# A change to a kernel

A Trainium2 kernel in Tile. Each change is traced through the code before it is run; then its result is given, and at the end why.

## The inputs

From the reference program:

~~~python
D_MODEL = 1024
BATCH = 1
SEQ = 1024
DEPTH = 1
CHUNK = 64
Q_BLOCK = 128
POOL_WIDTH = D_MODEL // 2
POOL_WINDOWS = (2, 4, 8, 16)
N_POOL_GROUPS = len(POOL_WINDOWS)
POOL_GROUP = POOL_WIDTH // N_POOL_GROUPS
SB_HEAD_DIM = 64
SB_HEADS = (D_MODEL // 2) // SB_HEAD_DIM
SB_WIDTH = SB_HEADS * SB_HEAD_DIM
IN_WIDTH = POOL_WIDTH + 3 * SB_WIDTH
N_BRANCHES = 2
D_FF = 4 * D_MODEL
RMS_EPS = 1e-6
kernel_name = "hybrid_pool_stickbreak_block"
_drawn_inputs = setup_inputs
def setup_inputs(seed: int = 0) -> dict:
    key = jax.random.key(seed)
    ks = jax.random.split(key, 20)
    f32 = jnp.float32
    nrm = lambda k, shape, fan_in: jax.random.normal(k, shape, f32) * (fan_in ** -0.5)
    gain = lambda k, n: 1.0 + 0.02 * jax.random.normal(k, (n,), f32)
    return {
        "x": jax.random.normal(ks[0], (BATCH, SEQ, D_MODEL), f32),
        "g_pre_mix": gain(ks[1], D_MODEL),
        "w_in": nrm(ks[2], (D_MODEL, IN_WIDTH), D_MODEL),
        "w_pool_mix": nrm(ks[3], (N_POOL_GROUPS, POOL_GROUP, POOL_GROUP), POOL_GROUP),
        "pool_scale": gain(ks[4], POOL_WIDTH),
        "w_br_pool": nrm(ks[5], (POOL_WIDTH, D_MODEL), POOL_WIDTH),
        "w_br_sb": nrm(ks[6], (SB_WIDTH, D_MODEL), SB_WIDTH),
        "w_gate": nrm(ks[7], (D_MODEL, N_BRANCHES * D_MODEL), D_MODEL),
        "b_gate": 0.01 * jax.random.normal(ks[8], (N_BRANCHES * D_MODEL,), f32),
        "w_out": nrm(ks[9], (D_MODEL, D_MODEL), D_MODEL),
        "g_post_mix": gain(ks[10], D_MODEL),
        "g_pre_mlp": gain(ks[11], D_MODEL),
        "w_up": nrm(ks[12], (D_MODEL, D_FF), D_MODEL),
        "w_down": nrm(ks[13], (D_FF, D_MODEL), D_FF),
        "g_post_mlp": gain(ks[14], D_MODEL),
    }
def setup_inputs(seed=0):
    import zlib
    import numpy as np
    out = dict(_drawn_inputs(seed))
    spreads = {}
    factors = {'g_pre_mix': 3.071,
     'pool_scale': 13.29,
     'b_gate': 23.428,
     'g_post_mix': 10.557,
     'g_pre_mlp': 37.414,
     'g_post_mlp': 60.537}
    for name, (base, spread) in spreads.items():
        noise = np.random.default_rng([zlib.crc32(name.encode()), seed]).standard_normal(out[name].shape)
        drawn = base * np.exp(spread * noise) if base else spread * noise
        out[name] = __import__('jax').numpy.asarray(drawn.astype(out[name].dtype))
    for name, factor in factors.items():
        out[name] = (out[name] * factor).astype(out[name].dtype)
    return out
~~~

## The kernel

This version passes the check below. Parts that the changes do not touch are left out, as marked.

~~~python
import concourse.bass as bass
import concourse.tile as tile
from concourse import mybir
F32 = mybir.dt.float32
F32R = mybir.dt.float32r
BF16 = mybir.dt.bfloat16
AF = mybir.ActivationFunctionType
ALU = mybir.AluOpType
PSUM = bass.MemoryType.PSUM
DRAM = bass.MemoryType.DRAM
P = 128
H = 512
NK = 8
EPS = 1e-6
TABLES = "natural_log_exp_and_others"
N_U, N_QK, N_V, N_G, N_BR, N_OUT, N_UP, N_DN = 4, 8, 4, 16, 8, 8, 32, 32
O_U = 0
O_QK = O_U + N_U
O_V = O_QK + N_QK
O_G = O_V + N_V
O_BR = O_G + N_G
O_OUT = O_BR + N_BR
O_UP = O_OUT + N_OUT
O_DN = O_UP + N_UP
N_W = O_DN + N_DN
V_PRE_MIX, V_POST_MIX, V_PRE_MLP, V_POST_MLP, V_PSC, V_BG, N_VEC = 0, 8, 16, 24, 32, 36, 52
class Block:
    def __init__(self, tc, x, w, wmix, vec, eye, eyeb, maskb, rcnt, out):
        self.tc, self.nc = tc, tc.nc
        self.x, self.w, self.wmix, self.vec, self.out = x, w, wmix, vec, out
        self.consts = (eye, eyeb, maskb, rcnt)
        self.sched = []
        self.next_prep = 0
        self.prepped = {}
        self.side, self.side_at, self.steps = None, None, 0
    def prep(self, key, g):
        nc = self.nc
        raw = self.wp.tile([P, 1024], F32, name="wraw", tag="wraw", bufs=2)
        nc.sync.dma_start(raw, self.w[g])
        hi = self.wp.tile([P, 1024], F32R, name="whi", tag="whi", bufs=3)
        lo = self.wp.tile([P, 1024], F32R, name="wlo", tag="wlo", bufs=3)
        nc.scalar.copy(hi, raw)
        nc.vector.tensor_sub(lo, raw, hi.bitcast(F32))
        self.prepped[key] = (hi, lo)
    def weights(self, key, ahead=1):
        i = self.order_at[key]
        while self.next_prep <= min(i + ahead, len(self.order) - 1):
            k, g = self.order[self.next_prep]
            self.prep(k, g)
            self.next_prep += 1
        return self.prepped[key]
    def set_order(self, order):
        self.order = order
        self.order_at = {k: i for i, (k, _) in enumerate(order)}
        assert len(self.order_at) == len(order)
    def mm3(self, ps, terms, first=True, last=True):
        nc = self.nc
        n = len(terms)
        for i, (wh, wl, rh, rl) in enumerate(terms):
            nc.tensor.matmul(ps, wh, rh, start=first and i == 0, stop=False)
            nc.tensor.matmul(ps, wh, rl, start=False, stop=False)
            nc.tensor.matmul(ps, wl, rh, start=False, stop=last and i == n - 1)
    def dense_steps(self, ps, wt, rhs, c0=0, cn=H):
        wh, wl = wt
        rh, rl = rhs
        for k in range(NK):
            a, b, c = slice(k * P, k * P + P), slice(c0, c0 + cn), (k == 0, k == NK - 1)
            self.mm3(ps, [(wh[:, a], wl[:, a], rh[:, k, b], rl[:, k, b])], *c)
            self.tick()
            yield
    def dense(self, ps, wt, rhs, c0=0, cn=H):
        for _ in self.dense_steps(ps, wt, rhs, c0, cn):
            pass
    def beside(self, gen):
        self.side, self.steps = gen, 0
        self.side_at = next(gen, None)
    def tick(self):
        self.steps += 1
        while self.side_at is not None and self.steps >= self.side_at:
            self.side_at = next(self.side, None)
    def finish_side(self):
        while self.side_at is not None:
            self.side_at = next(self.side, None)
    def rstd(self, ms, pool, tmp, n=H, bufs=2, out=None):
        nc = self.nc
        y = out if out is not None else pool.tile([P, H], F32, name="ny", tag="ny", bufs=bufs)[:, :n]
        b = pool.tile([P, H], F32, name="nb", tag=tmp[0], bufs=tmp[1])[:, :n]
        if self.table_inst is not None:
            with self.tc.issue_after(self.table_inst):
                nc.scalar.activation(y, ms, AF.Ln, bias=self.eps)
        else:
            nc.scalar.activation(y, ms, AF.Ln, bias=self.eps)
        nc.scalar.activation(y, y, AF.Exp, scale=-0.5)
        nc.vector.scalar_tensor_tensor(out=b, in0=ms, scalar=EPS, in1=y, op0=ALU.add, op1=ALU.mult)
        nc.vector.tensor_mul(b, b, y)
        nc.vector.scalar_tensor_tensor(out=y, in0=b, scalar=-3.0, in1=y, op0=ALU.add, op1=ALU.mult)
        return y
    def split_gain(self, src, gain, r, hi, lo, pool):
        nc = self.nc
        n = src.shape[-1]
        f = pool.tile([P, H], F32, name="nf", tag="nf", bufs=4)[:, :n]
        nc.vector.scalar_tensor_tensor(out=f, in0=src, scalar=gain, in1=r, op0=ALU.mult, op1=ALU.mult)
        nc.scalar.copy(hi, f)
        nc.vector.tensor_sub(lo, f, hi.bitcast(F32))
    def build(self):
        tc, nc = self.tc, self.nc
        self.table_inst = None
        order = [(("u", g), O_U + g) for g in (0, 1, 2, 3)]
# ... lines 109 to 129 left out
        order += [(("out", hf, e), O_OUT + e) for hf in range(2) for e in range(8)]
        for c in range(4):
            if c == 0:
                order += [(("up", c, f, hf), O_UP + 8 * c + f) for hf in range(2) for f in range(8)]
            else:
                order += [(("up", c, f), O_UP + 8 * c + f) for f in range(8)]
            if c == 3:
                order += [(("dn", c, e, hf), O_DN + 8 * c + e) for hf in range(2) for e in range(8)]
# ... lines 138 to 140 left out
        cp = tc.alloc_tile_pool(name="const", bufs=1, side="left")
        self.wp = tc.alloc_tile_pool(name="weights", bufs=1, side="left")
        self.big = tc.alloc_tile_pool(name="big", bufs=1, side="left")
        dp = tc.alloc_tile_pool(name="scratch", bufs=1, space=DRAM)
        self.gscr = [dp.tile([P, 1024], F32, name=f"gscr{i}") for i in range(16)]
        self.yscr = [dp.tile([P, 1024], F32, name=f"yscr{i}") for i in range(4)]
        self.xscr = [[dp.tile([P, H], F32, name=f"xscr{h}_{e}") for e in range(8)] for h in range(2)]
        nc.scalar.preload_act_table_set(TABLES)
        self.ones = cp.tile([P, P], F32, name="ones")
        nc.vector.memset(self.ones, 1.0 / 1024.0)
        self.one1 = cp.tile([P, 1], F32, name="one1")
        nc.vector.memset(self.one1, 1.0)
        self.eps = cp.tile([P, 1], F32, name="eps")
        nc.vector.memset(self.eps, EPS)
        self.vt = cp.tile([P, N_VEC], F32, name="vt")
        nc.gpsimd.dma_start(self.vt, self.vec)
        self.gn = cp.tile([P, 32], F32, name="gn")
        nc.vector.tensor_scalar(out=self.gn, in0=self.vt[:, 0:32], scalar1=-0.5, scalar2=None, op0=ALU.mult)
        self.eye = cp.tile([P, P], F32, name="eye")
        self.eyeb = cp.tile([P, P], BF16, name="eyeb")
        self.maskb = cp.tile([P, P], BF16, name="maskb")
        self.rcnt = cp.tile([P, 16], F32, name="rcnt")
        self.rp = tc.alloc_tile_pool(name="row", bufs=1, side="left")
        self.rb = [self.rp.tile([P, H], F32, name=f"rb{h}") for h in range(2)]
        self.rcol = cp.tile([P, NK], F32, name="rcol")
        self.dps = tc.alloc_tile_pool(name="att_d", bufs=2, space=PSUM)
        self.zps = tc.alloc_tile_pool(name="att_z", bufs=1, space=PSUM)
# ... lines 168 to 171 left out
        for p in (self.big, self.wp, cp, dp):
            p.release()
    def phase_in(self):
        tc, nc = self.tc, self.nc
        pa = tc.alloc_tile_pool(name="in_a", bufs=1, side="right")
        xs = [pa.tile([P, NK, H], F32, name=f"x{h}") for h in range(2)]
        def load(h, k):
            nc.sync.dma_start(xs[h][:, k : k + 2, :], self.x[h][:, k : k + 2, :])
        load(0, 0)
        self.weights(("u", 0), 0)
        load(0, 2)
        self.weights(("u", 1), 0)
        load(0, 4)
        load(0, 6)
        self.weights(("u", 2), 0)
        for k in range(0, NK, 2):
            load(1, k)
# ... lines 189 to 192 left out
        for h in range(2):
            hi = self.big.tile([P, NK, H], F32R, name=f"hT_hi{h}", tag=f"big_hi{h}")
            lo = self.big.tile([P, NK, H], F32R, name=f"hT_lo{h}", tag=f"big_lo{h}")
            self.hT.append((hi, lo))
            acc = pa.tile([P, H], F32, name="acc", bufs=2)
# ... lines 198 to 205 left out
            for k in range(NK):
                sq = pa.tile([P, H], F32, name="sq", bufs=3) if k else acc
                nc.scalar.activation(sq, xs[h][:, k, :], AF.Square)
                if k:
                    nc.gpsimd.tensor_add(acc, acc, sq)
        def stats(h):
            ms = self.zps.tile([P, H], F32, name="ms", tag="at", bufs=1)
            nc.tensor.matmul(ms, self.ones, accs[h], start=True, stop=True)
            self.rstd(ms, pa, ("sq", 3), out=self.rb[h])
            rt = self.zps.tile([P, H], F32, name="rt", tag="at", bufs=1)
            for j in range(4):
                nc.tensor.transpose(rt[:, j * P : j * P + P], self.rb[h][:, j * P : j * P + P], self.eye)
            nc.vector.tensor_copy(
                self.rcol[:, 4 * h : 4 * h + 4].rearrange("p (j o) -> p j o", o=1),
                rt.rearrange("p (j o) -> p j o", o=P)[:, :, 0:1],
            )
        z0 = self.zps.tile([P, 1024], F32, name="zu0", tag="z", bufs=2)
        z1 = self.zps.tile([P, 1024], F32, name="zu1", tag="z", bufs=2)
        d2 = [self.dps.tile([P, H], F32, name="du", tag="d") for _ in range(2)]
# ... lines 225 to 231 left out
        def stats_side():
            yield 2
            stats(0)
            yield 14
            stats(1)
        pb = None
# ... lines 238 to 244 left out
        kw = dict(side="right", reuse_waits="tile")
        self.op = tc.alloc_tile_pool(name="oT", bufs=1, **kw)
        self.qp = tc.alloc_tile_pool(name="qk", bufs=1, **kw)
        self.vp = tc.alloc_tile_pool(name="v", bufs=1, **kw)
        pb = tc.alloc_tile_pool(name="in_b", bufs=1, **kw)
        self.sp = pb
        self.qk, self.v = {}, {}
        def u_out(g, ps):
            if g not in us:
                us[g] = pb.tile([P, 1024], F32, name="u", tag="u", bufs=2)
            for h, d in ps:
                nc.vector.tensor_mul(us[g][:, h * H : h * H + H], d, self.rb[h])
        wm = pb.tile([P, 4, P], F32, name="wm", tag="win", bufs=2)
        nc.gpsimd.dma_start(wm, self.wmix)
        wmh = pb.tile([P, 4, P], F32R, name="wmh")
        wml = pb.tile([P, 4, P], F32R, name="wml")
        nc.scalar.copy(wmh, wm)
        nc.vector.tensor_sub(wml, wm, wmh.bitcast(F32))
        def pool_group(g):
            u = us[g]
            cur = u
            for i in range(g + 1):
                sh = 1 << i
                nxt = pb.tile([P, 1024], F32, name="win", tag="win", bufs=2)
                nc.vector.tensor_add(nxt[:, sh:], cur[:, sh:], cur[:, : 1024 - sh])
                nc.scalar.copy(nxt[:, :sh], cur[:, :sh])
                cur = nxt
            w = 1 << (g + 1)
            nc.vector.scalar_tensor_tensor(
                out=cur[:, w:], in0=cur[:, w:], scalar=1.0 / w, in1=u[:, w:], op0=ALU.mult, op1=ALU.subtract
            )
            nc.vector.tensor_mul(cur[:, :w], cur[:, :w], self.rcnt[:, :w])
            nc.vector.tensor_sub(cur[:, :w], cur[:, :w], u[:, :w])
            return cur
        def pool_mix(g, cur):
            for h in range(2):
                c = slice(h * H, h * H + H)
                ph = pb.tile([P, H], F32R, name="ph")
                pq = pb.tile([P, H], F32R, name="pq")
                nc.scalar.copy(ph, cur[:, c])
                nc.vector.tensor_sub(pq, cur[:, c], ph.bitcast(F32))
                d = self.zps.tile([P, H], F32, name="dm", tag="o", bufs=1)
                self.mm3(d, [(wmh[:, g, :], wml[:, g, :], ph, pq)])
                nc.scalar.activation(cur[:, c], d, AF.Copy, scale=self.vt[:, V_PSC + g : V_PSC + g + 1])
            nc.gpsimd.dma_start(self.yscr[g], cur)
        u_out(2, list(enumerate(dst[2])))
        pooled = pool_group(2)
        for h in range(2):
            d = self.dps.tile([P, H], F32, name="du", tag="d")
# ... lines 294 to 306 left out
        for _ in range(6):
# ... lines 308 to 310 left out
        for _ in range(10):
# ... lines 312 to 315 left out
    def run(self, gen):
        for _ in gen:
            pass
    def job_qk(self, kind, p, h):
        nc = self.nc
        d = self.dps.tile([P, H], F32, name="dqk", tag="d")
        if (kind, p) not in self.qk:
            self.qk[(kind, p)] = [
                self.qp.tile([P, 1024], F32R, name=f"{kind}{2 * p + i}", tag=kind, bufs=3) for i in range(2)
            ]
        ts = self.qk[(kind, p)]
        yield from self.dense_steps(d, self.weights((kind, p)), self.hT[h])
        sc = 0.125 if kind == "q" else 1.0
        c = slice(h * H, h * H + H)
        s = self.sp.tile([P, H], F32, name="qs", tag="gs", bufs=2)
# ... lines 331 to 335 left out
        if kind == "q" and h == 1:
            sw = []
            for i in range(2):
                s = self.qp.tile([P, 1024], F32R, name=f"qs{2 * p + i}", tag="qs", bufs=3)
# ... lines 340 to 343 left out
    def job_v(self, grp):
        nc = self.nc
        w = [self.weights(("v", grp, j), 1 - j) for j in range(2)]
        for t in (7, 6, 5, 4, 3, 2, 1, 0):
            d = self.dps.tile([P, H], F32, name="dv", tag="d")
# ... lines 349 to 358 left out
            v = self.vp.tile([P, 4, P], F32R, name=f"v{grp}_{t}", tag="v", bufs=12)
# ... lines 360 to 366 left out
    def job_gate(self, i, h):
        nc = self.nc
        d = self.dps.tile([P, H], F32, name="dg", tag="d")
        yield from self.dense_steps(d, self.weights(("g", i)), self.hT[h])
        s = self.sp.tile([P, H], F32, name="gs", tag="gs", bufs=2)
        nc.vector.tensor_mul(s, d, self.rb[h])
        nc.gpsimd.dma_start(self.gscr[i][:, h * H : h * H + H], s)
    def fillers(self, h):
        out = []
        for f in self.fill[h]:
            if f[0] == "v":
                out.append((16, self.vg) if f[1] == 0 else (32, self.job_v(f[1])))
            elif f[0] == "g":
                out += [(8, self.job_gate(f[1], hf)) for hf in range(2)]
            else:
                out += [(8, self.job_qk(f[0], f[1], hf)) for hf in range(2)]
        return out
    def att_scores(self, h, i):
        nc = self.nc
        p, j = h // 2, h % 2
        q, qs, k = self.qk[("q", p)][j], self.qk[("qs", p)][j], self.qk[("k", p)][j]
        w = (i + 1) * P
        z = self.zps.tile([P, 1024], F32, name="z", tag="z", bufs=2)
        pieces = [(0, max(256, min(H, w)))]
# ... lines 391 to 399 left out
        tl = self.tp.tile([P, 1024], F32, name="T", tag="T", bufs=4)
        t, zz = tl[:, :w], z[:, :w]
        nc.scalar.activation(t, zz, AF.Abs)
        nc.scalar.activation(t, t, AF.Exp, scale=-1.0)
# ... lines 404 to 410 left out
    def att_out(self, h, g, a):
        nc = self.nc
        o = self.zps.tile([P, 256], F32, name="o", tag="o", bufs=1)
        hd = (h % 4) * P
        for m in range(g + 1):
            diag = m == g
            at = self.zps.tile([P, H], F32, name="at", tag="at", bufs=1)
            hi = self.tp.tile([P, H], F32R, name="ahi", tag="ahi", bufs=2)
            lo = self.tp.tile([P, H], F32R, name="alo", tag="alo", bufs=2)
            for b, (s, tt) in enumerate(((2 * m + 1, 0), (2 * m + 1, 1), (2 * m, 0), (2 * m, 1))):
                if diag and b == 0:
                    continue
                nc.tensor.transpose(at[:, b * P : b * P + P], a[tt][:, s * P : s * P + P], self.eye)
            self.pump(self.w_out)
            c0 = P if diag else 0
            if diag:
                nc.gpsimd.memset(hi[:, 0:P].bitcast(F32), 0.0)
                nc.gpsimd.memset(lo[:, 0:P].bitcast(F32), 0.0)
            nc.scalar.copy(hi[:, c0:], at[:, c0:])
            nc.vector.tensor_sub(lo[:, c0:], at[:, c0:], hi[:, c0:].bitcast(F32))
            for s, c in ((2 * m + 1, 0), (2 * m, 256)):
                v = self.v[(h // 4, s)].rearrange("p h x -> p (h x)")[:, hd : hd + P]
                nc.tensor.matmul(o, v, hi[:, c : c + 256], start=m == 0 and c == 0, stop=False)
                nc.tensor.matmul(o, v, lo[:, c : c + 256], start=False, stop=diag and c == 256)
        b = 64 * (h % 2)
        u = self.sp.tile([P, 256], F32, name="ou", tag="ou", bufs=1)
        nc.scalar.copy(u[64:128, :], o[64:128, :])
        nc.vector.tensor_add(self.oT[h // 2][b : b + 64, g * 256 : g * 256 + 256], o[0:64, :], u[64:128, :])
    def pump(self, share):
        self.credit += share
        while self.credit >= 1.0 and self.queue:
            self.credit -= 1.0
            self.advance()
        if not self.queue:
            self.credit = 0.0
    def advance(self):
        if next(self.queue[0], self) is self:
            self.queue.pop(0)
    def phase_attention(self):
        tc = self.tc
        self.oT = [self.op.tile([P, 1024], F32, name=f"oT{p}") for p in range(4)]
        kw = dict(side="right", reuse_waits="tile")
        self.tp = tc.alloc_tile_pool(name="att", bufs=1, **kw)
        self.sp = tc.alloc_tile_pool(name="att_s", bufs=1, **kw)
        self.credit, self.queue = 0.0, []
        self.w_out = 2.0
        prev = None
        for h in range(8):
            while self.queue:
                self.advance()
            fl = self.fillers(h)
            n = sum(a for a, _ in fl)
            self.queue = [g for _, g in fl]
            w_in = max(0.0, (n - 10 * self.w_out) / 36.0)
            for g in (3, 2, 1, 0):
                a = []
                for i in (2 * g, 2 * g + 1):
                    a.append(self.att_scores(h, i))
                    self.pump(w_in * (i + 1))
                if prev is not None:
                    while prev[0] == 0 and self.queue and (0, 0) not in self.v:
                        self.advance()
                    while prev[0] == 4 and self.queue and (1, 0) not in self.v:
                        self.advance()
                    self.att_out(*prev)
                prev = (h, g, a)
        while self.queue:
            self.advance()
        self.queue = [g for _, g in self.fillers(8)]
        for _ in range(8):
            self.advance()
        self.w_out = 8.0
        self.att_out(*prev)
        while self.queue:
            self.advance()
        for p in (self.sp, self.tp, self.vp, self.qp, self.zps, self.dps, self.rp):
            p.release()
    def phase_post(self):
        tc, nc = self.tc, self.nc
        pp = tc.alloc_tile_pool(name="post", bufs=1, side="right", reuse_waits="tile")
        self.ps = tc.alloc_tile_pool(name="ps", bufs=7, space=PSUM, reuse_waits="tile")
        oh, ol, yh, yl = [], [], [], []
        for g in range(4):
            r = pp.tile([P, 1024], F32, name="yr", tag="gate", bufs=4)
            nc.sync.dma_start(r, self.yscr[g])
            yh.append(pp.tile([P, 1024], F32R, name=f"yh{g}"))
            yl.append(pp.tile([P, 1024], F32R, name=f"yl{g}"))
            nc.scalar.copy(yh[g], r)
            nc.vector.tensor_sub(yl[g], r, yh[g].bitcast(F32))
        for p in range(4):
            oh.append(pp.tile([P, 1024], F32R, name=f"oh{p}"))
            ol.append(pp.tile([P, 1024], F32R, name=f"ol{p}"))
            nc.scalar.copy(oh[p], self.oT[p])
            nc.vector.tensor_sub(ol[p], self.oT[p], oh[p].bitcast(F32))
        mg = []
        for h in range(2):
            hi = self.big.tile([P, NK, H], F32R, name=f"mg_hi{h}", tag=f"big_hi{h}")
            lo = self.big.tile([P, NK, H], F32R, name=f"mg_lo{h}", tag=f"big_lo{h}")
            mg.append((hi, lo))
        after = self.last_exp
        for e in range(8):
            gates = []
            for i in (e, 8 + e):
                gt = pp.tile([P, 1024], F32, name="gate", tag="gate", bufs=4)
# ... lines 515 to 517 left out
                gates.append(gt)
            wh, wl = self.weights(("br", e))
            for h in range(2):
                c = slice(h * H, h * H + H)
                ts = []
                for b, (xh, xl) in enumerate(((yh, yl), (oh, ol))):
                    d = self.ps.tile([P, H], F32, name="dbr", tag="d")
                    k0 = 4 * b
                    self.mm3(
                        d,
                        [
                            (wh[:, (k0 + k) * P : (k0 + k + 1) * P], wl[:, (k0 + k) * P : (k0 + k + 1) * P],
                             xh[k][:, c], xl[k][:, c])
                            for k in range(4)
                        ],
                    )
                    t = pp.tile([P, H], F32, name=f"t{b}", bufs=2)
                    nc.vector.tensor_mul(t, gates[b][:, c], d)
                    ts.append(t)
                nc.vector.tensor_add(ts[0], ts[0], ts[1])
                hi, lo = mg[h]
                nc.scalar.copy(hi[:, e, :], ts[0])
                nc.vector.tensor_sub(lo[:, e, :], ts[0], hi[:, e, :].bitcast(F32))
# ... lines 541 to 544 left out
        self.hp = tc.alloc_tile_pool(name="h2", bufs=1, side="right", reuse_waits="tile")
        ch = tc.alloc_tile_pool(name="chain", bufs=1, side="right", reuse_waits="tile")
        self.h2 = []
        for h in range(2):
            mix = []
            acc = ch.tile([P, H], F32, name="acc", bufs=1)
            def mix_out(e, d):
                m = ch.tile([P, H], F32, name="mix", tag="mix", bufs=12)
                nc.scalar.copy(m, d)
                sq = ch.tile([P, H], F32, name="sq", tag="nf", bufs=4) if e else acc
                nc.scalar.activation(sq, d, AF.Square)
                if e:
                    nc.vector.tensor_add(acc, acc, sq)
                mix.append(m)
            for e in range(8):
                d = self.ps.tile([P, H], F32, name="do", tag="d")
                for k, _ in enumerate(self.dense_steps(d, self.weights(("out", h, e)), mg[h])):
                    if k == 3 and e:
                        mix_out(e - 1, prev)
                prev = d
            mix_out(7, prev)
            self.finish_side()
            hi = self.hp.tile([P, NK, H], F32R, name=f"h2_hi{h}", tag=f"h2_hi{h}")
            lo = self.hp.tile([P, NK, H], F32R, name=f"h2_lo{h}", tag=f"h2_lo{h}")
            self.h2.append((hi, lo))
            self.beside(self.chain(ch, h, mix, acc, hi, lo))
        self.ch = ch
    def chain(self, ch, h, mix, acc, hi, lo):
        nc = self.nc
        yield 4
        ms = self.ps.tile([P, H], F32, name="ms", tag="ms", bufs=1)
        nc.tensor.matmul(ms, self.ones, acc, start=True, stop=True)
        r = self.rstd(ms, ch, ("nf", 4))
        acc2 = ch.tile([P, H], F32, name="acc2", bufs=1)
        for e in range(8):
            yield 8 + 3 * e
            xr = ch.tile([P, H], F32, name="xr", bufs=2)
            nc.sync.dma_start(xr, self.x[h][:, e, :])
            m = mix[e]
            nc.vector.scalar_tensor_tensor(
                out=m, in0=m, scalar=self.gn[:, V_POST_MIX + e : V_POST_MIX + e + 1], in1=r,
                op0=ALU.mult, op1=ALU.mult,
            )
            nc.vector.tensor_add(m, m, xr)
            nc.gpsimd.dma_start(self.xscr[h][e], m)
            sq = ch.tile([P, H], F32, name="sq", tag="nf", bufs=4) if e else acc2
            nc.scalar.activation(sq, m, AF.Square)
            if e:
                nc.vector.tensor_add(acc2, acc2, sq)
        yield 38
        ms = self.ps.tile([P, H], F32, name="ms", tag="ms", bufs=1)
        nc.tensor.matmul(ms, self.ones, acc2, start=True, stop=True)
        r = self.rstd(ms, ch, ("nf", 4))
        for e in range(8):
            yield 42 + 2 * e
            self.split_gain(mix[e], self.gn[:, V_PRE_MLP + e : V_PRE_MLP + e + 1], r, hi[:, e, :], lo[:, e, :], ch)
    def phase_mlp(self):
        tc, nc = self.tc, self.nc
        mp = None
        def up(c, f, h, wt, aT):
            d = self.ps.tile([P, H], F32, name="du", tag="d")
            self.dense(d, wt, self.h2[h])
            r = (
                mp.tile([P, H], F32, name="r", tag="r", bufs=3)
                if mp is not None
                else self.ch.tile([P, H], F32, name="r", tag="nf", bufs=4)
            )
            hi, lo = aT[h]
            nc.scalar.activation(r, d, AF.Relu)
            nc.scalar.activation(hi[:, f, :], r, AF.Square)
            nc.vector.tensor_mul(r, r, r)
            nc.vector.tensor_sub(lo[:, f, :], r, hi[:, f, :].bitcast(F32))
        def down(c, e, h, wt, aT):
            d = self.ps.tile([P, H], F32, name="dd", tag="d")
            self.dense(d, wt, aT[h])
            if c == 0:
                nc.scalar.copy(ff[h][e], d)
            else:
                nc.vector.tensor_add(ff[h][e], ff[h][e], d)
        for c in range(4):
            aT = []
            for h in range(2):
                aT.append((
                    self.big.tile([P, NK, H], F32R, name=f"a_hi{h}", tag=f"big_hi{h}"),
                    self.big.tile([P, NK, H], F32R, name=f"a_lo{h}", tag=f"big_lo{h}"),
                ))
            if c == 0:
                for h in range(2):
                    for f in range(8):
                        up(c, f, h, self.weights(("up", c, f, h)), aT)
                    if h == 0:
                        self.finish_side()
                        self.ch.release()
                        mp = tc.alloc_tile_pool(name="mlp", bufs=1, side="right", reuse_waits="tile")
                        ff = [[mp.tile([P, H], F32, name=f"ff{i}_{e}") for e in range(8)] for i in range(2)]
# ... lines 640 to 651 left out
            for h in range(2):
                t = self.hp.tile([P, NK, H], F32, name=f"x1_{h}", tag=f"h2_hi{h}")
# ... lines 654 to 656 left out
            for h in range(2):
                acc = mp.tile([P, H], F32, name="acc", bufs=1)
                for e in range(8):
                    down(c, e, h, self.weights(("dn", c, e, h)), aT)
                    sq = mp.tile([P, H], F32, name="sq", tag="r", bufs=3) if e else acc
                    nc.scalar.activation(sq, ff[h][e], AF.Square)
                    if e:
                        nc.vector.tensor_add(acc, acc, sq)
                ms = self.ps.tile([P, H], F32, name="ms", tag="ms", bufs=1)
                nc.tensor.matmul(ms, self.ones, acc, start=True, stop=True)
                r = self.rstd(ms, mp, ("r", 3), bufs=1)
                for e in range(8):
                    t = ff[h][e]
# ... lines 670 to 673 left out
                    nc.vector.tensor_add(t, t, x1[h][:, e, :])
                    (nc.sync, nc.gpsimd)[e % 2].dma_start(self.out[h, e], t)
# ... lines 676 to 682 left out
    def tiles(w, n):
        k, e = w.shape
        return w.reshape(k // P, P, e // n, n).transpose(2, 1, 0, 3).reshape(e // n, P, -1)
# ... lines 686 to 689 left out
    br = np.concatenate([tiles(a["w_br_pool"], P), tiles(a["w_br_sb"], P)], 2)
    dn = np.concatenate([tiles(a["w_down"][c * 1024 : (c + 1) * 1024], P) for c in range(4)], 0)
# ... lines 692 to 695 left out
    vec = np.concatenate([a[n].reshape(-1, P).T for n in names], 1)
# ... lines 697 to 705 left out
def kernel(**inputs):
# ... lines 707 to 710 left out
    args = {
        n: nc.dram_tensor(n, t.shape, mybir.dt.from_np(t.dtype), kind="ExternalInput").ap() for n, t in arrays.items()
    }
    args["out"] = nc.dram_tensor("out", (2, 8, P, H), F32, kind="ExternalOutput").ap()
# ... lines 715 to 719 left out
~~~

## The check

Each version is built for the chip and then run in the instruction-level simulator with its race detector on. The run must end, and the outputs must be finite and agree with the reference within bounds. A version can fail by a data race, a semaphore race, a deadlock, NaN or inf, wrong values, a read of memory that it has not written, or a refusal by the build. The simulator fills memory that was never written with NaN and refuses most reads of bytes that still belong to an earlier tile. Tile gives a tile its slot at its first write; tiles of one tag take their slots in the order in which the code first writes them, while other ready work may be reordered; a deadlock over slots is found when the kernel is built.

## Change 1, to the kernel above

~~~diff
--- before.py
+++ after.py
@@ -33,25 +33,37 @@
         self.next_prep = 0
         self.prepped = {}
         self.side, self.side_at, self.steps = None, None, 0
-    def prep(self, key, g):
+    def prep(self, key, g, slot=None, pieces=1, load=None):
         nc = self.nc
         raw = self.wp.tile([P, 1024], F32, name="wraw", tag="wraw", bufs=2)
-        nc.sync.dma_start(raw, self.w[g])
-        hi = self.wp.tile([P, 1024], F32R, name="whi", tag="whi", bufs=3)
-        lo = self.wp.tile([P, 1024], F32R, name="wlo", tag="wlo", bufs=3)
-        nc.scalar.copy(hi, raw)
-        nc.vector.tensor_sub(lo, raw, hi.bitcast(F32))
+        if slot is None:
+            hi = self.wp.tile([P, 1024], F32R, name="whi", tag="whi", bufs=3)
+            lo = self.wp.tile([P, 1024], F32R, name="wlo", tag="wlo", bufs=3)
+        else:
+            if slot % 2 == 0:
+                t = self.hp.tile([P, 4, 1024], F32R, name="stash", tag=f"h2_lo{slot // 2}")
+                self.stash[slot] = t[:, 0, :], t[:, 1, :]
+                self.stash[slot + 1] = t[:, 2, :], t[:, 3, :]
+            hi, lo = self.stash[slot]
+        n = 1024 // pieces
+        for i in range(pieces):
+            c = slice(i * n, i * n + n)
+            nc.sync.dma_start(raw[:, c], self.w[g][:, c])
+            nc.scalar.copy(hi[:, c], raw[:, c])
+            nc.vector.tensor_sub(lo[:, c], raw[:, c], hi[:, c].bitcast(F32))
+            if load is not None:
+                load()
         self.prepped[key] = (hi, lo)
     def weights(self, key, ahead=1):
         i = self.order_at[key]
         while self.next_prep <= min(i + ahead, len(self.order) - 1):
-            k, g = self.order[self.next_prep]
-            self.prep(k, g)
+            k, g = self.order[self.next_prep][:2]
+            self.prep(k, g, *self.order[self.next_prep][2:])
             self.next_prep += 1
         return self.prepped[key]
     def set_order(self, order):
         self.order = order
-        self.order_at = {k: i for i, (k, _) in enumerate(order)}
+        self.order_at = {o[0]: i for i, o in enumerate(order)}
         assert len(self.order_at) == len(order)
     def mm3(self, ps, terms, first=True, last=True):
         nc = self.nc
@@ -127,14 +139,17 @@
                 else:
                     order.append((f, O_QK + 2 * f[1] + (f[0] == "k")))
         order += [(("br", e), O_BR + e) for e in range(8)]
-        order += [(("out", hf, e), O_OUT + e) for hf in range(2) for e in range(8)]
+        order += [(("out", 0, e), O_OUT + e) for e in range(8)]
+        order += [(("out", 1, e), O_OUT + e) for e in (4, 3, 2, 1, 0)]
         for c in range(4):
             if c == 0:
-                order += [(("up", c, f, hf), O_UP + 8 * c + f) for hf in range(2) for f in range(8)]
+                order += [(("up", c, f, 0), O_UP + f) for f in range(8)]
+                order += [(("up", c, f, 1), O_UP + f) for f in (4, 3, 2, 1, 0)]
             else:
                 order += [(("up", c, f), O_UP + 8 * c + f) for f in range(8)]
             if c == 3:
-                order += [(("dn", c, e, hf), O_DN + 8 * c + e) for hf in range(2) for e in range(8)]
+                order += [(("dn", c, e, 0), O_DN + 8 * c + e, e if e < 4 else None) for e in range(8)]
+                order += [(("dn", c, 4, 1), O_DN + 8 * c + 4), (("dn", c, 5, 2), O_DN + 8 * c + 5)]
             else:
                 order += [(("dn", c, e), O_DN + 8 * c + e) for e in range(8)]
         self.set_order(order)
@@ -143,7 +158,8 @@
         self.big = tc.alloc_tile_pool(name="big", bufs=1, side="left")
         dp = tc.alloc_tile_pool(name="scratch", bufs=1, space=DRAM)
         self.gscr = [dp.tile([P, 1024], F32, name=f"gscr{i}") for i in range(16)]
-        self.yscr = [dp.tile([P, 1024], F32, name=f"yscr{i}") for i in range(4)]
+        self.yscr = [[dp.tile([P, 1024], F32R, name=f"yscr{i}_{j}") for j in range(2)] for i in range(4)]
+        self.stash = {}
         self.xscr = [[dp.tile([P, H], F32, name=f"xscr{h}_{e}") for e in range(8)] for h in range(2)]
         nc.scalar.preload_act_table_set(TABLES)
         self.ones = cp.tile([P, P], F32, name="ones")
@@ -153,7 +169,7 @@
         self.eps = cp.tile([P, 1], F32, name="eps")
         nc.vector.memset(self.eps, EPS)
         self.vt = cp.tile([P, N_VEC], F32, name="vt")
-        nc.gpsimd.dma_start(self.vt, self.vec)
+        nc.sync.dma_start(self.vt, self.vec)
         self.gn = cp.tile([P, 32], F32, name="gn")
         nc.vector.tensor_scalar(out=self.gn, in0=self.vt[:, 0:32], scalar1=-0.5, scalar2=None, op0=ALU.mult)
         self.eye = cp.tile([P, P], F32, name="eye")
@@ -169,23 +185,24 @@
         self.phase_attention()
         self.phase_post()
         self.phase_mlp()
-        for p in (self.big, self.wp, cp, dp):
+        for p in (self.rp, self.big, self.wp, cp, dp):
             p.release()
     def phase_in(self):
         tc, nc = self.tc, self.nc
         pa = tc.alloc_tile_pool(name="in_a", bufs=1, side="right")
         xs = [pa.tile([P, NK, H], F32, name=f"x{h}") for h in range(2)]
-        def load(h, k):
-            nc.sync.dma_start(xs[h][:, k : k + 2, :], self.x[h][:, k : k + 2, :])
-        load(0, 0)
-        self.weights(("u", 0), 0)
-        load(0, 2)
+        def load(h, k, n):
+            nc.sync.dma_start(xs[h][:, k : k + n, :], self.x[h][:, k : k + n, :])
+        todo = [(0, 1, 1), (0, 2, 2)]
+        load(0, 0, 1)
+        self.prep(*self.order[0], pieces=2, load=lambda: load(*todo.pop(0)))
+        self.next_prep = 1
         self.weights(("u", 1), 0)
-        load(0, 4)
-        load(0, 6)
+        load(0, 4, 2)
+        load(0, 6, 2)
         self.weights(("u", 2), 0)
         for k in range(0, NK, 2):
-            load(1, k)
+            load(1, k, 2)
         for t, src in zip((self.eye, self.eyeb, self.maskb, self.rcnt), self.consts):
             nc.gpsimd.dma_start(t, src)
         self.hT = []
@@ -207,7 +224,7 @@
                 sq = pa.tile([P, H], F32, name="sq", bufs=3) if k else acc
                 nc.scalar.activation(sq, xs[h][:, k, :], AF.Square)
                 if k:
-                    nc.gpsimd.tensor_add(acc, acc, sq)
+                    nc.vector.tensor_add(acc, acc, sq)
         def stats(h):
             ms = self.zps.tile([P, H], F32, name="ms", tag="at", bufs=1)
             nc.tensor.matmul(ms, self.ones, accs[h], start=True, stop=True)
@@ -277,16 +294,20 @@
             nc.vector.tensor_sub(cur[:, :w], cur[:, :w], u[:, :w])
             return cur
         def pool_mix(g, cur):
+            sc = self.vt[:, V_PSC + g : V_PSC + g + 1]
             for h in range(2):
                 c = slice(h * H, h * H + H)
-                ph = pb.tile([P, H], F32R, name="ph")
-                pq = pb.tile([P, H], F32R, name="pq")
+                ph, pq, yh, yl = [pb.tile([P, H], F32R, name=n, tag="pf", bufs=3) for n in ("ph", "pq", "yh", "yl")]
                 nc.scalar.copy(ph, cur[:, c])
                 nc.vector.tensor_sub(pq, cur[:, c], ph.bitcast(F32))
                 d = self.zps.tile([P, H], F32, name="dm", tag="o", bufs=1)
                 self.mm3(d, [(wmh[:, g, :], wml[:, g, :], ph, pq)])
-                nc.scalar.activation(cur[:, c], d, AF.Copy, scale=self.vt[:, V_PSC + g : V_PSC + g + 1])
-            nc.gpsimd.dma_start(self.yscr[g], cur)
+                nc.scalar.activation(yh, d, AF.Copy, scale=sc)
+                nc.vector.scalar_tensor_tensor(
+                    out=yl, in0=d, scalar=sc, in1=yh.bitcast(F32), op0=ALU.mult, op1=ALU.subtract
+                )
+                for t, scr in zip((yh, yl), self.yscr[g]):
+                    nc.gpsimd.dma_start(scr[:, c].bitcast(F32), t.bitcast(F32))
         u_out(2, list(enumerate(dst[2])))
         pooled = pool_group(2)
         for h in range(2):
@@ -327,7 +348,7 @@
         yield from self.dense_steps(d, self.weights((kind, p)), self.hT[h])
         sc = 0.125 if kind == "q" else 1.0
         c = slice(h * H, h * H + H)
-        s = self.sp.tile([P, H], F32, name="qs", tag="gs", bufs=2)
+        s = self.sp.tile([P, H], F32, name="qs", tag="gs", bufs=1 if p == 0 else 2)
         nc.vector.scalar_tensor_tensor(out=s, in0=d, scalar=sc, in1=self.rb[h], op0=ALU.mult, op1=ALU.mult)
         for i in range(2):
             b, o = 64 * i, 64 - 64 * i
@@ -483,23 +504,28 @@
         self.att_out(*prev)
         while self.queue:
             self.advance()
-        for p in (self.sp, self.tp, self.vp, self.qp, self.zps, self.dps, self.rp):
+        for p in (self.sp, self.tp, self.vp, self.qp, self.zps, self.dps):
             p.release()
     def phase_post(self):
         tc, nc = self.tc, self.nc
         pp = tc.alloc_tile_pool(name="post", bufs=1, side="right", reuse_waits="tile")
         self.ps = tc.alloc_tile_pool(name="ps", bufs=7, space=PSUM, reuse_waits="tile")
-        oh, ol, yh, yl = [], [], [], []
-        for g in range(4):
-            r = pp.tile([P, 1024], F32, name="yr", tag="gate", bufs=4)
-            nc.sync.dma_start(r, self.yscr[g])
-            yh.append(pp.tile([P, 1024], F32R, name=f"yh{g}"))
-            yl.append(pp.tile([P, 1024], F32R, name=f"yl{g}"))
-            nc.scalar.copy(yh[g], r)
-            nc.vector.tensor_sub(yl[g], r, yh[g].bitcast(F32))
+        oh, ol = [], []
         for p in range(4):
             oh.append(pp.tile([P, 1024], F32R, name=f"oh{p}"))
             ol.append(pp.tile([P, 1024], F32R, name=f"ol{p}"))
+        ts = {}
+        for t in range(2):
+            pp.tile([P, H], F32, name="t", tag=f"t{t}", bufs=2)
+        yy = {}
+        pp.tile([P, 1024], F32, name="gate", tag="gate", bufs=4)
+        for n in ("h0", "l2", "l1", "l0", "h3", "h2", "h1", "l3"):
+            yy[n] = pp.tile([P, 1024], F32R, name="y" + n)
+        yh, yl = [[yy[f"{c}{g}"] for g in range(4)] for c in "hl"]
+        for g in range(4):
+            for t, scr in zip((yh[g], yl[g]), self.yscr[g]):
+                nc.sync.dma_start(t.bitcast(F32), scr.bitcast(F32))
+        for p in range(4):
             nc.scalar.copy(oh[p], self.oT[p])
             nc.vector.tensor_sub(ol[p], self.oT[p], oh[p].bitcast(F32))
         mg = []
@@ -508,36 +534,40 @@
             lo = self.big.tile([P, NK, H], F32R, name=f"mg_lo{h}", tag=f"big_lo{h}")
             mg.append((hi, lo))
         after = self.last_exp
+        xs = ((yh, yl), (oh, ol))
+        def branch(e, b, gate):
+            wh, wl = self.weights(("br", e))
+            xh, xl = xs[b]
+            for h in range(2):
+                c = slice(h * H, h * H + H)
+                d = self.ps.tile([P, H], F32, name="dbr", tag="d")
+                k0 = 4 * b
+                self.mm3(
+                    d,
+                    [
+                        (wh[:, (k0 + k) * P : (k0 + k + 1) * P], wl[:, (k0 + k) * P : (k0 + k + 1) * P],
+                         xh[k][:, c], xl[k][:, c])
+                        for k in range(4)
+                    ],
+                )
+                t = pp.tile([P, H], F32, name="t", tag=f"t{b}", bufs=2)
+                nc.vector.tensor_mul(t, gate[:, c], d)
+                ts[b, h] = t
+        def merge(e):
+            for h in range(2):
+                hi, lo = mg[h]
+                nc.vector.tensor_add(ts[0, h], ts[0, h], ts[1, h])
+                nc.scalar.copy(hi[:, e, :], ts[0, h])
+                nc.vector.tensor_sub(lo[:, e, :], ts[0, h], hi[:, e, :].bitcast(F32))
         for e in range(8):
-            gates = []
-            for i in (e, 8 + e):
+            for b in range(2):
+                i = 8 * b + e
                 gt = pp.tile([P, 1024], F32, name="gate", tag="gate", bufs=4)
                 nc.sync.dma_start(gt, self.gscr[i])
                 with tc.issue_after(after.ins):
                     after = nc.scalar.activation(gt, gt, AF.Sigmoid, bias=self.vt[:, V_BG + i : V_BG + i + 1])
-                gates.append(gt)
-            wh, wl = self.weights(("br", e))
-            for h in range(2):
-                c = slice(h * H, h * H + H)
-                ts = []
-                for b, (xh, xl) in enumerate(((yh, yl), (oh, ol))):
-                    d = self.ps.tile([P, H], F32, name="dbr", tag="d")
-                    k0 = 4 * b
-                    self.mm3(
-                        d,
-                        [
-                            (wh[:, (k0 + k) * P : (k0 + k + 1) * P], wl[:, (k0 + k) * P : (k0 + k + 1) * P],
-                             xh[k][:, c], xl[k][:, c])
-                            for k in range(4)
-                        ],
-                    )
-                    t = pp.tile([P, H], F32, name=f"t{b}", bufs=2)
-                    nc.vector.tensor_mul(t, gates[b][:, c], d)
-                    ts.append(t)
-                nc.vector.tensor_add(ts[0], ts[0], ts[1])
-                hi, lo = mg[h]
-                nc.scalar.copy(hi[:, e, :], ts[0])
-                nc.vector.tensor_sub(lo[:, e, :], ts[0], hi[:, e, :].bitcast(F32))
+                branch(e, b, gt)
+            merge(e)
         with tc.issue_after(after.ins):
             self.table_inst = nc.scalar.preload_act_table_set(TABLES).ins
         pp.release()
@@ -546,23 +576,26 @@
         ch = tc.alloc_tile_pool(name="chain", bufs=1, side="right", reuse_waits="tile")
         self.h2 = []
         for h in range(2):
-            mix = []
+            mix = {}
             acc = ch.tile([P, H], F32, name="acc", bufs=1)
-            def mix_out(e, d):
-                m = ch.tile([P, H], F32, name="mix", tag="mix", bufs=12)
+            def mix_out(e, d, first):
+                m = ch.tile([P, H], F32, name="mix", tag="mix", bufs=11)
                 nc.scalar.copy(m, d)
-                sq = ch.tile([P, H], F32, name="sq", tag="nf", bufs=4) if e else acc
+                sq = acc if first else ch.tile([P, H], F32, name="sq", tag="nf", bufs=4)
                 nc.scalar.activation(sq, d, AF.Square)
-                if e:
+                if not first:
                     nc.vector.tensor_add(acc, acc, sq)
-                mix.append(m)
-            for e in range(8):
+                mix[e] = m
+            order = range(8) if h == 0 else range(7, -1, -1)
+            prev = None
+            for e in order:
                 d = self.ps.tile([P, H], F32, name="do", tag="d")
-                for k, _ in enumerate(self.dense_steps(d, self.weights(("out", h, e)), mg[h])):
-                    if k == 3 and e:
-                        mix_out(e - 1, prev)
-                prev = d
-            mix_out(7, prev)
+                wt = self.weights(("out", 0 if e > 4 else h, e))
+                for k, _ in enumerate(self.dense_steps(d, wt, mg[h])):
+                    if k == 3 and prev is not None:
+                        mix_out(*prev, not mix)
+                prev = (e, d)
+            mix_out(*prev, False)
             self.finish_side()
             hi = self.hp.tile([P, NK, H], F32R, name=f"h2_hi{h}", tag=f"h2_hi{h}")
             lo = self.hp.tile([P, NK, H], F32R, name=f"h2_lo{h}", tag=f"h2_lo{h}")
@@ -571,13 +604,13 @@
         self.ch = ch
     def chain(self, ch, h, mix, acc, hi, lo):
         nc = self.nc
-        yield 4
+        yield 3
         ms = self.ps.tile([P, H], F32, name="ms", tag="ms", bufs=1)
         nc.tensor.matmul(ms, self.ones, acc, start=True, stop=True)
-        r = self.rstd(ms, ch, ("nf", 4))
+        r = self.rstd(ms, ch, ("nf", 4), bufs=1)
         acc2 = ch.tile([P, H], F32, name="acc2", bufs=1)
         for e in range(8):
-            yield 8 + 3 * e
+            yield 7 + 4 * e
             xr = ch.tile([P, H], F32, name="xr", bufs=2)
             nc.sync.dma_start(xr, self.x[h][:, e, :])
             m = mix[e]
@@ -587,40 +620,43 @@
             )
             nc.vector.tensor_add(m, m, xr)
             nc.gpsimd.dma_start(self.xscr[h][e], m)
+            g = self.gn[:, V_PRE_MLP + e : V_PRE_MLP + e + 1]
+            nc.scalar.activation(hi[:, e, :], m, AF.Copy, scale=g)
+            nc.vector.scalar_tensor_tensor(
+                out=lo[:, e, :], in0=m, scalar=g, in1=hi[:, e, :].bitcast(F32), op0=ALU.mult, op1=ALU.subtract
+            )
             sq = ch.tile([P, H], F32, name="sq", tag="nf", bufs=4) if e else acc2
             nc.scalar.activation(sq, m, AF.Square)
             if e:
                 nc.vector.tensor_add(acc2, acc2, sq)
-        yield 38
+        yield 44
         ms = self.ps.tile([P, H], F32, name="ms", tag="ms", bufs=1)
         nc.tensor.matmul(ms, self.ones, acc2, start=True, stop=True)
-        r = self.rstd(ms, ch, ("nf", 4))
-        for e in range(8):
-            yield 42 + 2 * e
-            self.split_gain(mix[e], self.gn[:, V_PRE_MLP + e : V_PRE_MLP + e + 1], r, hi[:, e, :], lo[:, e, :], ch)
+        self.rstd(ms, ch, ("nf", 4), out=self.rb[h])
     def phase_mlp(self):
         tc, nc = self.tc, self.nc
         mp = None
         def up(c, f, h, wt, aT):
             d = self.ps.tile([P, H], F32, name="du", tag="d")
             self.dense(d, wt, self.h2[h])
-            r = (
+            t = (
                 mp.tile([P, H], F32, name="r", tag="r", bufs=3)
                 if mp is not None
                 else self.ch.tile([P, H], F32, name="r", tag="nf", bufs=4)
             )
             hi, lo = aT[h]
-            nc.scalar.activation(r, d, AF.Relu)
-            nc.scalar.activation(hi[:, f, :], r, AF.Square)
-            nc.vector.tensor_mul(r, r, r)
-            nc.vector.tensor_sub(lo[:, f, :], r, hi[:, f, :].bitcast(F32))
-        def down(c, e, h, wt, aT):
-            d = self.ps.tile([P, H], F32, name="dd", tag="d")
-            self.dense(d, wt, aT[h])
+            nc.vector.scalar_tensor_tensor(out=t, in0=d, scalar=0.0, in1=self.rb[h], op0=ALU.min, op1=ALU.mult)
+            nc.scalar.activation(hi[:, f, :], t, AF.Square)
+            nc.vector.tensor_mul(t, t, t)
+            nc.vector.tensor_sub(lo[:, f, :], t, hi[:, f, :].bitcast(F32))
+        def down(c, e, h, wt, aT, c0=0, cn=H):
+            d = self.ps.tile([P, H], F32, name="dd", tag="d")[:, :cn]
+            self.dense(d, wt, aT[h], c0, cn)
+            t = ff[h][e][:, c0 : c0 + cn]
             if c == 0:
-                nc.scalar.copy(ff[h][e], d)
+                nc.scalar.copy(t, d)
             else:
-                nc.vector.tensor_add(ff[h][e], ff[h][e], d)
+                nc.vector.tensor_add(t, t, d)
         for c in range(4):
             aT = []
             for h in range(2):
@@ -629,14 +665,14 @@
                     self.big.tile([P, NK, H], F32R, name=f"a_lo{h}", tag=f"big_lo{h}"),
                 ))
             if c == 0:
-                for h in range(2):
-                    for f in range(8):
-                        up(c, f, h, self.weights(("up", c, f, h)), aT)
-                    if h == 0:
-                        self.finish_side()
-                        self.ch.release()
-                        mp = tc.alloc_tile_pool(name="mlp", bufs=1, side="right", reuse_waits="tile")
-                        ff = [[mp.tile([P, H], F32, name=f"ff{i}_{e}") for e in range(8)] for i in range(2)]
+                for f in range(8):
+                    up(c, f, 0, self.weights(("up", c, f, 0)), aT)
+                self.finish_side()
+                self.ch.release()
+                mp = tc.alloc_tile_pool(name="mlp", bufs=1, side="right", reuse_waits="tile")
+                ff = [[mp.tile([P, H], F32, name=f"ff{i}_{e}") for e in range(8)] for i in range(2)]
+                for f in range(7, -1, -1):
+                    up(c, f, 1, self.weights(("up", c, f, 0 if f > 4 else 1)), aT)
             else:
                 for f in range(8):
                     wt = self.weights(("up", c, f))
@@ -654,25 +690,42 @@
                 for e in range(8):
                     nc.gpsimd.dma_start(t[:, e, :], self.xscr[h][e])
                 x1.append(t)
-            for h in range(2):
-                acc = mp.tile([P, H], F32, name="acc", bufs=1)
+            def norm(h, acc, c0, cn):
+                c = slice(c0, c0 + cn)
+                ms = self.ps.tile([P, H], F32, name="ms", tag="ms", bufs=1)[:, :cn]
+                nc.tensor.matmul(ms, self.ones, acc, start=True, stop=True)
+                r = self.rb[h][:, c]
+                self.rstd(ms, mp, ("r", 3), n=cn, out=r)
+                yield 0
                 for e in range(8):
-                    down(c, e, h, self.weights(("dn", c, e, h)), aT)
-                    sq = mp.tile([P, H], F32, name="sq", tag="r", bufs=3) if e else acc
-                    nc.scalar.activation(sq, ff[h][e], AF.Square)
-                    if e:
-                        nc.vector.tensor_add(acc, acc, sq)
-                ms = self.ps.tile([P, H], F32, name="ms", tag="ms", bufs=1)
-                nc.tensor.matmul(ms, self.ones, acc, start=True, stop=True)
-                r = self.rstd(ms, mp, ("r", 3), bufs=1)
-                for e in range(8):
-                    t = ff[h][e]
+                    t = ff[h][e][:, c]
                     nc.vector.scalar_tensor_tensor(
                         out=t, in0=t, scalar=self.gn[:, V_POST_MLP + e : V_POST_MLP + e + 1], in1=r,
                         op0=ALU.mult, op1=ALU.mult,
                     )
-                    nc.vector.tensor_add(t, t, x1[h][:, e, :])
-                    (nc.sync, nc.gpsimd)[e % 2].dma_start(self.out[h, e], t)
+                    nc.vector.tensor_add(t, t, x1[h][:, e, c])
+                    (nc.sync, nc.gpsimd)[e % 2].dma_start(self.out[h, e][:, c], t)
+                    yield 0
+            parts = ((0, 0, H, range(8)), (1, 0, 256, (5, 6, 7, 0, 1, 2, 3, 4)), (1, 256, 256, (6, 7, 4, 0, 1, 2, 3, 5)))
+            for i, (h, c0, cn, order) in enumerate(parts):
+                acc = mp.tile([P, H], F32, name="acc", bufs=2)[:, :cn]
+                for j, e in enumerate(order):
+                    key = ("dn", c, e, 1 if i and e == 4 else 2 if i == 2 and e == 5 else 0)
+                    down(c, e, h, self.weights(key), aT, c0, cn)
+                    sq = mp.tile([P, H], F32, name="sq", tag="r", bufs=3)[:, :cn] if j else acc
+                    nc.scalar.activation(sq, ff[h][e][:, c0 : c0 + cn], AF.Square)
+                    if j:
+                        nc.vector.tensor_add(acc, acc, sq)
+                self.finish_side()
+                gen = norm(h, acc, c0, cn)
+                def paced(gen=gen):
+                    at = 4
+                    yield at
+                    for _ in gen:
+                        at += 6
+                        yield at
+                self.beside(paced())
+            self.finish_side()
         mp.release()
         self.hp.release()
         self.ps.release()
~~~

### Trace

1. Hunks in order.
- `prep`: optional stash slot (pool hp, tags `h2_lo0/1`), pieces, load callback. `weights`/`set_order` accept longer entries.
- Order: `out`, `up` c=0 and `dn` c=3 reuse resident weights.
- build: `yscr` becomes hi/lo F32R DRAM pairs; `vt` loads on sync; `rp` (rb, 4 KiB) lives to the end.
- phase_in: split first loads; `acc` adds go to VectorE.
- `pool_mix`: four tiles on tag `pf`, bufs 3; yh/yl go to DRAM. `gs` bufs 1 for p=0.
- phase_post: yh/yl loaded by DMA; unwritten placeholder tiles; branch/merge split; `mix` 11 bufs; h=1 runs e=7..0.
- chain: h2 without rstd; the rstd goes to rb. `up`: min and multiply by rb.
- c=3 down: three column parts with paced `norm`.

2. First loads. The pieces are 0:512 and 512:1024, and each pops one load: (0,1,1), then (0,2,2). With `load(0, 0, 1)`, `load(0, 4, 2)` and `load(0, 6, 2)`, k=0..7 is covered. `next_prep = 1` makes `weights(("u", 1), 0)` prepare entry 1. Closed.

3. `pf`: four tiles in three slots. First writes come as ph, pq, yh, yl. Does yl wait for itself? yl needs ph's or pq's slot, whose last reader is `mm3`; yh already needs d, so `mm3` precedes it. The next half's ph and pq wait for earlier readers and DMAs only. No cycle. In yl's instruction only d is in PSUM, which meets the Trainium skill's limit (PSUM page) of one PSUM tensor input on VectorE. yl reads yh, so the ScalarE and VectorE reads of that bank are ordered.

4. yscr. Each `scr[:, c]` is written for both halves before phase_post reads all of it; Tile tracks DRAM tiles. Both ends are bitcast to F32, so the sync DMA does not cast; the Trainium skill (DMA page) reserves casts for GpSimd and counts an F32R destination as one. The values were rounded to F32R on writing. `gs` has 1 buffer for p=0 and 2 otherwise; which jobs run in in_b is left out.

5. Post pool. The names h0..h3 and l0..l3 are all in the list, so yh/yl resolve. The placeholders are never written, so take no slot. `ts[b, h]` uses two slots per b, and merge(e) frees them before e+1 in code order. Gates: one live of four in code order.

6. Out weights, three `whi` slots. At h=0, e=7, lookahead prepares `("out", 1, 4)` while 5, 6, 7 are resident and read again by h=1. Does that block? h=1 reads 7 first, and that matmul depends on nothing from the new tile; its completion releases a slot. Then 6 and 5 need no prep, and e=4 prepares 3. `up` c=0 follows the same pattern: 7, 6, 5, then 4..0. Closed: tile 7's readers do not wait for the blocked write.

7. Mix, 11 slots. h=1's fourth mix needs a slot from h=0; chain step e=0 uses mix[0] at tick 7, and the last is at 35. h=1's fourth mix is emitted near tick 36. acc is read by the ms matmul at tick 3, before h=1's first write. `not mix` is true only for the first call, so acc is initialised at e=7 there.

8. Algebra. `rstd` returns about -2/sqrt, and gn holds -0.5 gain. h2 is now m·gn, so the pre-activation is d·rb with rb negative. It is positive when d is below 0, and `min(d,0)*rb` is the ReLU. Squaring follows. hi is rounded m·g and lo is m·g minus hi, so the pair is complete. The column factor rb commutes with the contraction.

9. rb. h=0's chain writes rb[0] at tick 44 of out h=1, before any `up`. h=1's chain is forced by `finish_side` before up h=1. `norm` overwrites rb only after the c=3 ups in code. WAR dependencies are tracked by Tile.

10. Stash. `("dn",3,0,0)` is prepared at up(3,7), before the final h2_lo0 reads. Its first write waits for them; they need nothing from it. Tile [P,4,1024] is 16384 bytes, as is [P,8,512]. Slots 0,1 use h2_lo0 and 2,3 use h2_lo1. x1 uses h2_hi only.

11. c=3 rotation. Part 0 uses 4 once; afterwards 5, 6, 7 are resident. `(dn,3,4,1)` waits for 5, whose last reader is part 1's first trip. In part 1's last trip, `(dn,3,5,2)` is prepared; 6, 7 and the new 4 are live. Part 2 starts with 6, freeing one. Middle trips 0..3 read the stash; the last reads key 2. No cycle.

12. Norm pacing. ms is emitted at tick 4, outputs every 6 ticks, and `finish_side` completes the rest before the next `beside`. Parts 1 and 2 touch columns 0:256 and 256:512 of ff[1], rb[1] and out. `sq ... if j else acc` sets acc on the first trip. PSUM: seven `d` and one `ms`, eight banks.

13. Space in bytes. Printed const tiles padded to 32: 2048. Weights 32768, big 65536, row 4096: left side 104448. Post: oT 16384 + pp 90112 gives 210944. Chain: h2 65536 + ch 40960 gives 210944, the same as before the change (100352 + 65536 + 45056). MLP: 65536 + ff 32768 + r 6144 + acc 4096 gives 212992. The limit from the Trainium skill's SBUF page is 224 − 16 KiB = 212992. It fits with nothing spare. Tiles in the unprinted build and phase_mlp lines would alter this, and the skill says only "about 208".

14. in_b: pf adds 2048 and `gs` drops 2048, so its printed total is unchanged.

15. Weighing. No ordering, value or slot fault was found. The riskiest new access is lookahead preparation into occupied weight slots; it closes because `order = range(8) if h == 0 else range(7, -1, -1)` reads a resident tile first. The remaining risk is a build refusal for the MLP pool, which exactly meets the limit. The forecast is a pass.

Verdict before the run: it passes the check (chance of passing: 77 in 100).

### Result

The version was refused by the build.

~~~text
ValueError: Not enough space for pool "mlp" with 42 kb per partition, max_allocated=0 in MemoryType.SB. There was 41.84375 kb per partition left
  Pool allocated at kernel.py:672
  line 769, in kernel: Block(tc, **args).build()
  line 189, in build: p.release()
~~~

## Trying a fix

The message says that pool "mlp" needs 42 KiB per partition and 41.84375 KiB was left, so it is 160 bytes short. The printed tiles give the 42: `ff` 16 × 2 = 32, tag `r` 3 × 2 = 6, `acc` with `bufs=2` 4. The old pool also came to 42, with `ny` 2 and one `acc` 2. The room shrank because the row pool `rp`, 4 KiB, now lives until `build` ends, while the change spent the 2 KiB of `ny` on a second `acc`. Step 13 counted an exact fit; where the 160 bytes lie is not shown. A repair must free 160 bytes. `rb` must stay, since `up` and `norm` use it; the second `acc` is unneeded, because `norm` emits its `ms` matmul at tick 4, before the next part's first write at tick 8.

~~~diff
--- before.py
+++ after.py
@@ -709,5 +709,5 @@
             parts = ((0, 0, H, range(8)), (1, 0, 256, (5, 6, 7, 0, 1, 2, 3, 4)), (1, 256, 256, (6, 7, 4, 0, 1, 2, 3, 5)))
             for i, (h, c0, cn, order) in enumerate(parts):
-                acc = mp.tile([P, H], F32, name="acc", bufs=2)[:, :cn]
+                acc = mp.tile([P, H], F32, name="acc", bufs=1)[:, :cn]
                 for j, e in enumerate(order):
                     key = ("dn", c, e, 1 if i and e == 4 else 2 if i == 2 and e == 5 else 0)
~~~

The pool drops to 40 KiB against 41.84375 left. The new risk is the shared `acc` slot: the next part's first Square waits for the previous `ms` matmul, which stands earlier in code and needs nothing from that Square. The `chain` pool's single `acc` follows the same pattern, with its tile() call before the old tile's last read. What remains is a fault hidden behind the refusal, such as the stash or the weight rotation, whose orders look closed. Chance of passing: 85 in 100.

The patched version passed the check.

The run confirms that `mlp` fits with one `acc` and that no deadlock, race or wrong value hid behind the refusal; the patched version was not run on a chip. The patch cures the fault for the check. It gives up the second `acc`, so a part's first `Square` now waits for the previous `ms` matmul. Cutting tag `r` to two buffers frees as much, untested. Where the 160 bytes lie stays open.

## Why change 1 failed

The rule comes from the message: the build compares what a pool requests per partition with what the pools still alive leave. A buffer count therefore has to fit the space at the phase that allocates the pool, whatever other buffer the same change removed from it.

In the earlier passing kernel, releasing `rp` before `phase_post` kept its 4096 bytes free for `mlp`.

On a chip. The build refuses this version, so no program exists and nothing reaches a chip.

The trace in hindsight. Step 13 went wrong. It reached 212992 bytes and concluded "It fits with nothing spare", taking 224 − 16 KiB as an exact limit. The SBUF page writes "≈208 KiB usable", and step 13 itself noted that unprinted tiles could change the sum. A printed sum exactly equal to an approximate limit does not support a fit.

Its printed arithmetic recounts correctly. Which allocation or reserve holds the missing 160 bytes is not shown.

The printed code did show the direction before the run: `self.rp` moved to the final release, and `acc` doubled just as `ny` went away. Step 15 named this refusal as "The remaining risk" yet ranked it below a weight-slot question already closed in steps 6 and 11. The patched version showed no second fault, in the simulator only.

To carry over. When a change keeps a pool alive into a later phase, re-add every later pool with its new buffer counts. Treat a printed sum that exactly meets an approximate limit, with lines left out, as a likely refusal.
